# A change to a kernel

A Trainium2 kernel in raw Bass for eight cores. Each change is traced through the code before it is run; then its result is given, and at the end why.

## The inputs

From the reference program:

~~~python
D_MODEL = 1024
BATCH = 1
SEQ = 512
DEPTH = 1
N_META = 16
N_HEADS = 16
N_KV_HEADS = 4
HEAD_DIM = 64
Q_GROUP = N_HEADS // N_KV_HEADS
WINDOW = 128
BLOCK = 128
SSM_WIDTH = D_MODEL // 2
SSM_GROUP_CH = 16
SSM_GROUPS = SSM_WIDTH // SSM_GROUP_CH
SSM_STATE = 64
N_DIR = 2
DT_MIN = 1e-3
DT_MAX = 1e-1
D_FF = 2816
EPS = 1e-6
NEG = -1e30
ATTN_Q = N_HEADS * HEAD_DIM
ATTN_KV = N_KV_HEADS * HEAD_DIM
SPLITS = [ATTN_Q, ATTN_Q + ATTN_KV, ATTN_Q + 2 * ATTN_KV,
          ATTN_Q + 2 * ATTN_KV + SSM_WIDTH,
          ATTN_Q + 2 * ATTN_KV + SSM_WIDTH + D_MODEL]
IN_COLS = ATTN_Q + 2 * ATTN_KV + SSM_WIDTH + 2 * D_MODEL
kernel_name = "hybrid_s5_swa_macaron_encoder"
~~~

The reference program's inputs, by name, type and shape, before any split over the cores:

~~~text
x: float32 [1, 512, 1024]
meta_tokens: float32 [16, 1024]
ffn1_norm: float32 [1, 1024]
ffn1_w_gate: float32 [1, 1024, 2816]
ffn1_w_up: float32 [1, 1024, 2816]
ffn1_w_down: float32 [1, 2816, 1024]
mix_norm: float32 [1, 1024]
w_in: float32 [1, 1024, 4096]
ssm_lam_re: float32 [1, 2, 32, 64]
ssm_lam_im: float32 [1, 2, 32, 64]
ssm_log_dt: float32 [1, 2, 32]
ssm_b_re: float32 [1, 2, 32, 64, 16]
ssm_b_im: float32 [1, 2, 32, 64, 16]
ssm_c_re: float32 [1, 2, 32, 16, 64]
ssm_c_im: float32 [1, 2, 32, 16, 64]
ssm_d: float32 [1, 512]
ssm_w_glu: float32 [1, 512, 512]
attn_sink: float32 [1, 16]
w_branch_ssm: float32 [1, 512, 1024]
w_branch_attn: float32 [1, 1024, 1024]
w_out: float32 [1, 1024, 1024]
ffn2_norm: float32 [1, 1024]
ffn2_w_gate: float32 [1, 1024, 2816]
ffn2_w_up: float32 [1, 1024, 2816]
ffn2_w_down: float32 [1, 2816, 1024]
final_norm: float32 [1024]
~~~

## The kernel

This version passes the check below. Parts that the changes do not touch are left out, as marked.

~~~python
import math
from contextlib import ExitStack
import numpy as np
import concourse.bass as bass
from concourse import mybir
F32 = mybir.dt.float32
F32R = mybir.dt.float32r
ALU = mybir.AluOpType
ACT = mybir.ActivationFunctionType
AX = mybir.AxisListType
CORES = 8
P = 128
D = 1024
KD = D // P
SEQ, META = 512, 16
T = META + SEQ
OWN = SEQ // CORES
# ... lines 18 to 20 left out
FF = 2816
KF = FF // P
FH = KF // 2
# ... lines 24 to 26 left out
HEADS, KVH, DH, QG = 16, 4, 64, 4
WINDOW = 128
AHEAD = OWN + WINDOW
BLOCKS = (T - WINDOW - AHEAD) // OWN + 1
KEYS = AHEAD + BLOCKS * META + WINDOW
# ... lines 32 to 34 left out
SSM = GROUPS * CH
# ... lines 36 to 38 left out
NCH = T // CHUNK
OCH = OWN // CHUNK
PCH = 72
COL_Q, COL_K, COL_V = 0, HEADS * DH, (HEADS + KVH) * DH
COL_U = (HEADS + 2 * KVH) * DH
COL_GS = COL_U + SSM
COL_GA = COL_GS + D
# ... lines 46 to 50 left out
SLOTS, ADDED, MORE = 4, 3, 6
TILES = HEADS // 2
# ... lines 53 to 61 left out
C_U = 2 * (FH + KD)
C_K = C_U + 2
C_V = C_K + 1
C_Q = C_V + 1
C_GATE = C_Q + 4
C_GLU = C_GATE + 8
C_BA = C_GLU + 1
# ... lines 69 to 86 stand in the diff
    return [(i, c - SSM_AT - SSM_STAGES * i) for i in range(KS) if 0 <= c - SSM_AT - SSM_STAGES * i <= SSM_STAGES]
S_ADDED = SLOTS
S_HI = S_ADDED + ADDED
S_X = S_HI + 2
S_MORE = S_X + 1
S_SCAN = S_MORE + 2
S_KEYS = S_MORE + MORE + 1
N_SLOTS = S_KEYS + 1
OPENED = {S_HI: C_K, S_HI + 1: C_V, S_X: C_V, S_KEYS: C_GLU,
          **{n: C_U - 4 for n in range(S_ADDED, S_HI)}, **{n: C_Q + 7 for n in range(S_MORE, S_SCAN)},
          **{n: C_Q + 9 for n in range(S_SCAN, S_KEYS)}}
def slots():
    slot, before, last = [], [], {}
# ... lines 100 to 104 left out
        before.append(last.get(n, OPENED[n] if n in (S_HI, S_HI + 1, S_X) else None))
        last[n] = free[n] = c
    return slot, before
SLOT, BEFORE = slots()
# ... lines 109 to 121 left out
def after(eng, sem, n):
    if n > 0:
        eng.wait_ge(sem, n)
def build(nc, tokens, key_distance, ssm_mask, ffn1_norm, ffn1_w_gate, ffn1_w_up, ffn1_w_down, mix_norm, w_in,
# ... lines 126 to 128 left out
    with ExitStack() as ctx:
        def sb(name, shape, dt=F32, stack=ctx):
            return stack.enter_context(nc.sbuf_tensor(name, shape, dt))
        def sem(name):
            return ctx.enter_context(nc.semaphore(name))
        with ExitStack() as s0:
            xh = sb("xh", [P, KD, T], F32R, s0)
            xl = sb("xl", [P, KD, T], F32R, s0)
# ... lines 137 to 151 left out
        xn = dist_area[:, 0:KD * OWN].rearrange("p (k n) -> p k n", k=KD)
        sc = over_x(3, KEYS)
        y_row = over_x(2, 4 * P)
        pt = y_row[:, :, 0:KEYS].rearrange("p t (j n) -> p t j n", n=P)
# ... lines 156 to 164 left out
        ident = sb("ident", [P, P])
# ... lines 166 to 190 left out
        PS = ctx.enter_context(nc.psum_tensor("PS", [P, 8, 512], F32))
# ... lines 192 to 230 left out
            kT = sb("kT", [P, 2, T], stack=s2)
# ... lines 232 to 240 left out
        xo = sums[:, 0:KD * OWN].rearrange("p (k n) -> p k n", k=KD)
# ... lines 242 to 245 left out
        with ExitStack() as s2:
# ... lines 247 to 251 left out
            mg = sb("mg", [P, 2, 2, KD // 2, OWN], stack=s2)
            sqo = sb("sqo", [P, KD, OWN], stack=s2)
            yas = sb("yas", [P, KD, OWN], stack=s2)
            f1 = sb("f1", [P, 2, 4 * OWN], stack=s2)
# ... lines 256 to 259 left out
            more = sb("more", [P, MORE - 1, CW], stack=s2)
            ggs = sb("ggs", [P, KF, OWN], stack=s2)
# ... lines 262 to 274 left out
        w_hi, w_lo, chunk_done = sem("w_hi"), sem("w_lo"), sem("chunk_done")
        half_loaded = sem("half_loaded")
        x_tr, x_copied = sem("x_tr"), sem("x_copied")
        norms = [{k: sem(f"{k}_{n}") for k in ("sq_ready", "xh_ready", "sum_ready", "xl_ready", "ssq_mm", "var_ready",
# ... lines 279 to 285 left out
        u_mm, u_ready, k_mm, k_ready, v_ready = (sem(n) for n in ("u_mm", "u_ready", "k_mm", "k_ready", "v_ready"))
# ... lines 287 to 294 left out
        ev_ready, tr_mm, gates_ev, gates_sig = sem("ev_ready"), sem("tr_mm"), sem("gates_ev"), sem("gates_sig")
        (s_mm, biased, negm_ready, exp_done, p_ready, t_mm, pt_act, xk_ready, rk_mm, rk_ready, pv_mm, yas_ready, dist_in) = (
            sem(n) for n in ("s_mm", "biased", "negm_ready", "exp_done", "p_ready", "t_mm", "pt_act", "xk_ready", "rk_mm", "rk_ready",
                             "pv_mm", "yas_ready", "dist_in"))
        glu_sig, ysf_ready, mg_ready = (sem(n) for n in ("glu_sig", "ysf_ready", "mg_ready"))
        own = [{k: sem(f"own_{k}_{n}") for k in ("sq_ready", "ssq_mm", "var_ready", "rstd_ready", "xn_ready")}
               for n in (2, 3)]
        silu2, gg2 = sem("silu2"), sem("gg2")
# ... lines 303 to 305 left out
        def tile(t):
            return slice(t * P, min((t + 1) * P, T))
        def x_bank(k):
            return k + 1 if k < KD - 1 else 2
        def pair_of(bank):
            return PS[:, bank:bank + 2, 0:HALF]
        def in_halves(row):
            return row.rearrange("p (a n) -> p a n", a=2)
        def ssm_banks(c):
            part = c % (FH + KD)
            if part >= FH:
                return [2, 3, 6, 7]
            first = 4 * (1 - (c // (FH + KD) * FH + part) % 2)
            return [first, first + 1, first + 2, first + 3]
# ... lines 320 to 326 stand in the diff
        def of_keys(row):
            blocks = row[..., AHEAD:KEYS - WINDOW].rearrange("p (b n) -> p b n", n=META)
            return row[..., 0:AHEAD], blocks, row[..., KEYS - WINDOW:KEYS]
        def words(c):
            return FH * P if c < C_U and c % (FH + KD) >= FH else CW
# ... lines 332 to 335 left out
        def raw(c):
            n = SLOT[c]
            if n < S_ADDED:
                return ring[:, n]
            if n < S_HI:
                return added[:, n - S_ADDED] if n < S_HI - 1 else prm_slot
            if n < S_X:
                return wh_slot[:, n - S_HI]
            if n < S_MORE:
                return x_slot[:]
            if n == S_KEYS:
                return keys_slot[:]
            return more_in[:, (n - S_MORE) // 2] if n in (S_MORE, S_SCAN) else more[:, n - S_MORE - (1 if n < S_SCAN else 2)]
# ... lines 349 to 356 left out
        def kview(w):
            return w.rearrange("(k p) n -> p k n", p=P)
        @block.sync
        def _(sp):
            def weight_chunk(c, parts, first_half=None):
                if BEFORE[c] is not None:
                    sp.wait_ge(chunk_done, BEFORE[c] + 1)
                elif S_ADDED <= SLOT[c] < S_HI:
                    all_kept(sp)
                elif S_MORE <= SLOT[c] < S_SCAN:
                    sp.wait_ge(sin_mm, 2 * KS)
                elif S_SCAN <= SLOT[c] < S_KEYS:
                    sp.wait_ge(y_mm, KS)
                elif SLOT[c] == S_KEYS:
                    sp.wait_ge(pv_mm, TILES)
                if first_half is not None:
                    sp.dma_start(*first_half).then_inc(half_loaded, 16)
                for dst, src in parts:
                    sp.dma_start(dst, src).then_inc(w_loaded[SLOT[c]], LOAD // len(parts))
                if c == DIST_AFTER:
                    for b in (0, 1):
                        for dst, src in zip(of_keys(dist[b * OWN:(b + 1) * OWN, :]), key_pieces(key_distance)):
                            sp.dma_start(dst, src).then_inc(dist_in, 16)
            def cols_of(c, first, n, w, k0, nk, col):
                return (raw(c)[:, first:first + nk * n].rearrange("p (k n) -> p k n", k=nk),
                        kview(w)[:, k0:k0 + nk, col:col + n])
            for half in (0, 1):
                cols = slice(half * D // 2, (half + 1) * D // 2)
                sp.dma_start(x_nat[0:REST, FULL, cols], tokens[FULL * P:T, cols]).then_inc(x_loaded[half], 16)
                sp.dma_start(x_nat[:, 0:FULL, cols], tokens[0:FULL * P, cols].rearrange("(t p) n -> p t n", p=P)
                             ).then_inc(x_loaded[half], 16)
            for half in (0, 1):
                for f in range(half * FH, (half + 1) * FH):
                    c = c_up(f)
                    parts = [cols_of(c, 0, P, ffn1_w_gate[0], 0, KD, f * P),
                             cols_of(c, KD * P, P, ffn1_w_up[0], 0, KD, f * P)]
                    if c == 0:
                        weight_chunk(c, parts[1:], parts[0])
                    else:
                        weight_chunk(c, parts)
                for m in range(KD):
                    c = c_down(half, m)
                    weight_chunk(c, [cols_of(c, 0, P, ffn1_w_down[0], half * FH, 6, m * P),
# ... lines 400 to 439 stand in the diff
                    weight_chunk(c, [cols_of(c, 0, D, ffn2_w_down[0], 2 * j, 2, 0)])
                else:
                    weight_chunk(c, [cols_of(c, D, D, ffn2_w_down[0], 2 * j + 1, 1, 0)],
                                 cols_of(c, 0, D, ffn2_w_down[0], 2 * j, 1, 0))
            for h, part in enumerate(HALVES):
                sp.wait_ge(own[1]["xn_ready"], h + 1)
                sp.dma_start(out.rearrange("k p n -> p k n")[:, part], xn[:, part]).then_inc(stored, 16)
            sp.wait_ge(stored, 32)
        @block.gpsimd
        def _(pool):
# ... lines 450 to 498 left out
            def token_rstd(n):
                pool.wait_ge(norms[n]["var_ready"], 1)
                pool.tensor_tensor(rcol[:, 0:FULL + 1], var[:], expo[:].to_broadcast([P, FULL + 1]), ALU.pow
                                   ).then_inc(norms[n]["rcol_ready"], 1)
# ... lines 503 to 513 left out
            for k in range(KD):
                pool.wait_ge(norms[0]["sq_ready"], k + 1)
# ... lines 516 to 614 left out
            pool.wait_ge(chunk_done, C_U)
# ... lines 616 to 626 left out
            pool.wait_ge(chunk_done, C_V + 1)
# ... lines 628 to 644 left out
        def _(pe):
            def chunk_ready(c):
                if c < C_Q:
                    pe.wait_ge(w_hi, c + 2)
                    pe.wait_ge(w_lo, c + 2)
                else:
# ... lines 651 to 661 stand in the diff
                                            xt[:, k, a * HALF:(a + 1) * HALF],
                                            start=k == 0 and n == 0, stop=k == nk - 1 and n == 2)
# ... lines 664 to 675 stand in the diff
                for j in range(4):
                    o = TR_COL[b] + j * OWN
                    for h in (0, 1):
                        cols = slice((2 * j + h) * OWN, (2 * j + h + 1) * OWN)
                        ins = pe.matmul(PS[half_of(h), TR_BANK[b], o:o + OWN], ev[:, b % 2, cols], fold[:], start=True, stop=True)
                ins.then_inc(tr_mm, 1)
            def sum_squares(n):
                s = norms[n]
                pe.wait_ge(s["sum_ready"], KD + 1)
                for t in range(FULL + 1):
                    cols = tile(t)
# ... lines 687 to 705 left out
            def ssm_kernels(c):
                banks = ssm_banks(c)
# ... lines 708 to 720 left out
            def ssm_lags(c, h):
                banks = ssm_banks(c)
# ... lines 723 to 739 left out
            def up_chunk(f):
# ... lines 741 to 751 left out
                if f == 1:
                    pe.wait_ge(norms[0]["var_ready"], 1)
# ... lines 754 to 773 left out
                def beside(step):
# ... lines 775 to 779 left out
                if f == 1:
                    pe.wait_ge(norms[0]["rstd_ready"], 1)
                stand(4 * b + 2, c, KD, KD, xh, xl, beside=beside).then_inc(chunk_done, 1)
            def down_chunk(half, m):
# ... lines 784 to 791 left out
                def beside(step):
# ... lines 793 to 798 left out
                stand(down_bank(half, m), c, 0, FH, gh, gl, gl_ready if m == 0 else None, half * FH, beside
                      ).then_inc(chunk_done, 1)
# ... lines 801 to 820 left out
            for j in (0, 1):
                c = C_U + j
                chunk_ready(c)
                for t in (0, 1):
                    bt = 2 * j + t
# ... lines 826 to 832 stand in the diff
                    if bt == 1:
                        spread_rstd(1)
                        pe.wait_ge(norms[1]["rstd_ready"], 1)
# ... lines 836 to 842 stand in the diff
                back = slice(T - WINDOW, T)
                of_hi, of_lo = ((xh[:, :, 0:P], xl[:, :, 0:P]), xk, (xh[:, :, back], xl[:, :, back]))[t]
                for k in range(KD):
                    for n, (xt, w) in enumerate(((of_hi, hi(C_V)), (of_hi, left(C_V)), (of_lo, hi(C_V)))):
                        ins = pe.matmul(PS[:, bank, o:o + nv], xt[:, k, :],
# ... lines 848 to 866 stand in the diff
                pe.wait_ge(u_in[i // 2], 16 * CHUNK)
                after(pe, sin_ev, 6 * i)
                for ri, bank in ((0, 6), (1, 0)):
                    for g in range(GB):
                        for part in (F, B):
                            ins = pe.matmul(PS[part, bank + g // 4, (g % 4) * NCH:(g % 4 + 1) * NCH],
                                            w1b[par][:, ri, g, part], U[:, i * GB + g, :], start=True, stop=True)
                    ins.then_inc(sin_mm, 1)
            def ssm_output(i):
                par = i % 2
                pe.wait_ge(toep_in[par], 16 * (i // 2 + 1))
                pe.wait_ge(u_own_ready, 1)
                for h in (0, 1):
                    four = slice(4 * h, 4 * h + 4)
                    q = 2 * par + h
                    pe.matmul(PS[q * 32:(q + 1) * 32, Y_BANK[i // 2], :],
                              u_own[:, i * GB + 4 * h:i * GB + 4 * h + 4, :].rearrange("p g k -> p (g k)"),
                              toep[:, par, four, :].rearrange("p g n -> p (g n)"), start=True, stop=True)
                if i == 0:
                    pe.wait_ge(q_ready, 2)
                pe.wait_ge(c_paired, i + 1)
                pe.wait_ge(ahead_ready, i + 1)
                for m in (0, 1):
                    for n, c in enumerate((0, 0, 1, 2)):
                        for j in range(GB // 2):
                            ins = pe.matmul(PS[2 * CH * j:2 * CH * (j + 1), 4, i * OWN:(i + 1) * OWN],
                                            c_pair[:, c, j, m:m + 2, :].rearrange("p q c -> p (q c)"),
                                            W[:, n, 2 * j + m].rearrange("p t k -> p (t k)"),
                                            start=m == 0 and n == 0, stop=m == 1 and n == 3)
                ins.then_inc(y_mm, 1)
            def turn_y(n):
                pe.wait_ge(y_rows, n + 1)
                for t in range(CHUNK):
                    for h in (0, 1):
                        o = PS[h * OWN:(h + 1) * OWN, 5, n * P:(n + 1) * P].rearrange("p (r t k) -> p r t k", r=2, t=CHUNK)
                        ins = pe.matmul(o[:, :, t, :], y_row[:, n, t * 4 * CH:(t + 1) * 4 * CH], row_pick[:, h::2, :],
                                        start=True, stop=True)
                ins.then_inc(y_turned, 1)
            def scores(t):
                a, b, rp = t // 4, t // 2 % 2, t % 2
                part = slice(b * DH, (b + 1) * DH)
                if t == 0:
                    pe.wait_ge(sin_ev, 6 * KS)
                after(pe, biased, t - 3)
                q = qT[part, a, 2 * rp:2 * rp + 2, :].rearrange("p r n -> p (r n)")
                for dst, keys in zip(of_keys(PS[:, score_bank(t), 0:KEYS]), key_pieces(kT[part, a])):
                    ins = pe.matmul(dst, q, keys, start=True, stop=True)
                ins.then_inc(s_mm, 1)
            def turn_probs(t):
# ... lines 916 to 922 stand in the diff
                if t == 0:
                    pe.wait_ge(y_ev, 2)
                pe.wait_ge(pt_act, t + 1)
                dims = slice((2 * a + b) * DH, (2 * a + b + 1) * DH)
                for j in range(KTILES):
                    for r in (0, 1):
                        own = slice(r * OWN, (r + 1) * OWN)
                        ins = pe.matmul(PS[own, 4, t * OWN:(t + 1) * OWN], vt[:, j, dims], pt[:, t % 2, j, own],
# ... lines 931 to 934 left out
            ssm_input(0)
            chunk_ready(C_V)
            pe.wait_ge(k_ready, 2)
            pe.wait_ge(xk_ready, 1)
            for n, row in enumerate((rk, rstd_b[0:1, T - WINDOW:T])):
                ins = pe.matmul(PS[:, 5, 256 + n:257 + n], row, ones[0:1, 0:1], start=True, stop=True)
            ins.then_inc(rk_mm, 1)
            for t in range(KTILES):
                ins = value_tile(t)
# ... lines 944 to 986 stand in the diff
                    chunk_ready(C_GLU)
                    stream(ACC_BANK[B_GLU], C_GLU, lambda j: z[:, j * OWN:(j + 1) * OWN], KS, True, True
                           ).then_inc(chunk_done, 1)
                turn_probs(t)
            values(TILES - 1)
# ... lines 992 to 1048 stand in the diff
                                 start=j == 0, stop=j == KF // 2 - 1)
            for j in range(KF // 2 - 1):
                pe.wait_ge(gg2, j // 2 + 1)
                chunk_ready(C_DOWN2 + j)
                for n in (0, 1):
                    down_part(j, 0, n)
# ... lines 1055 to 1063 stand in the diff
            chunk_ready(C_END - 1)
            down_part(last, 1, 0).then_inc(down2_half, 1)
            down_part(last, 1, 1).then_inc(chunk_done, 1)
            for n in (0, 1):
                turn(B_DOWN2 + n)
            for h, part in enumerate(HALVES):
                pe.wait_ge(own[1]["sq_ready"], h + 1)
                for k in range(part.start, part.stop):
                    ins = pe.matmul(PS[0:OWN, 5, 0:1], sqo[:, k, :], ones[:, 0:1], start=k == 0, stop=k == KD - 1)
            ins.then_inc(own[1]["ssq_mm"], 1)
            pe.wait_ge(own[1]["rstd_ready"], 1)
# ... lines 1075 to 1077 left out
        def _(act):
            def tn(k):
                return prm[:, k]
            def split_hi(c):
                after(act, chunk_done, c - 1)
                act.wait_ge(w_loaded[SLOT[c]], LOAD * FILLS[c])
                act.activation(hi(c)[:, 0:words(c)], raw(c)[:, 0:words(c)], ACT.Copy).then_inc(w_hi, 1)
            def evacuate(b):
                if b == B_DOWN2:
                    act.wait_ge(down2_half, 1)
                else:
                    act.wait_ge(chunk_done, BLOCK_END[b] + 1)
                after(act, tr_mm, b - 1)
                dst, src = ev[:, b % 2], PS[:, ACC_BANK[b], :]
                if b < B_GATE:
                    dst = dst.rearrange("p (r b d) -> p r b d", b=2, r=QG)
                    src = src.rearrange("p (b r d) -> p r b d", b=2, r=QG)
                act.activation(dst, src, ACT.Copy).then_inc(ev_ready, 1)
            def norm_hi(n, k, ready, count):
                act.wait_ge(ready, count)
                act.activation(xh[:, k, :], hT[:, k, :], ACT.Copy, scale=gains[:, n, k:k + 1]
                               ).then_inc(norms[n]["xh_ready"], 1)
# ... lines 1100 to 1103 left out
            def rstd_out(n):
                act.wait_ge(norms[n]["bcast_mm"], 1)
                act.activation(rstd_b[:, 0:FULL * P], PS[:, 6, :], ACT.Copy)
                act.activation(rstd_b[:, FULL * P:T], PS[:, 7, 0:REST], ACT.Copy).then_inc(norms[n]["rstd_ready"], 1)
            def ssm_kernels(c, stages):
                banks = ssm_banks(c)
                for i, stage in ssm_slots(c):
# ... lines 1111 to 1116 left out
                    if stage == 4:
                        act.wait_ge(w1t_mm, i + 1)
                        after(act, w1_kept, 16 * i)
                        for ri in (0, 1):
                            act.activation(w1[:, ri].rearrange("p (a g) n -> p a (g n)", a=2),
                                           PS[:, banks[2 * ri]:banks[2 * ri] + 2, :], ACT.Copy).then_inc(w1_ev, 1)
                    if stage == 6:
                        act.wait_ge(lag_mm, i + 1)
                        after(act, lag0_ready, i)
                        act.activation(lag0, PS[:, banks[2], 0:P], ACT.Copy).then_inc(lag_ev, 1)
# ... lines 1127 to 1219 left out
            def state_inputs(i):
                after(act, sx_ready, i - 1)
                for ri, bank in ((0, 6), (1, 0)):
                    act.wait_ge(sin_mm, 2 * i + ri + 1)
                    def src(part):
                        return PS[part, bank:bank + 2, 0:4 * NCH].rearrange("p a (g k) -> p a g k", g=4)
                    def dst(part, cols):
                        return sin_[part, i % 2, ri, :, cols].rearrange("p (a g) k -> p a g k", a=2)
                    act.activation(dst(F, slice(0, NCH - OCH)), src(F)[:, :, :, OCH:NCH], ACT.Copy).then_inc(sin_ev, 1)
                    act.activation(dst(F, slice(NCH - OCH, NCH)), src(F)[:, :, :, 0:OCH], ACT.Copy).then_inc(sin_ev, 1)
                    act.activation(dst(B, slice(None, None, -1)), src(B), ACT.Copy).then_inc(sin_ev, 1)
            def queries(a):
                act.wait_ge(tr_mm, a + 1)
                act.activation(qT[:, a].rearrange("p r n -> p (r n)"), PS[:, 4, TR_COL[a]:TR_COL[a] + QG * OWN], ACT.Copy,
                               scale=DH ** -0.5).then_inc(q_ready, 1)
            def gates_out(n):
                act.wait_ge(tr_mm, B_GATE + n + 1)
                act.activation(gsig[:, 4 * n:4 * (n + 1), :].rearrange("p m n -> p (m n)"),
                               PS[:, TR_BANK[B_GATE + n], 0:4 * OWN], ACT.Copy).then_inc(gates_ev, 1)
            def y_out(n):
# ... lines 1240 to 1246 left out
                act.activation(y1[:, n * P:(n + 1) * P], PS[:, 4, n * P:(n + 1) * P], ACT.Copy).then_inc(y_ev, 1)
# ... lines 1248 to 1252 left out
            def values_out():
                act.wait_ge(rk_mm, 1)
                act.wait_ge(chunk_done, C_V + 1)
                act.activation(rcol[:, FULL + 1:FULL + 3], PS[:, 5, 256:258], ACT.Copy).then_inc(rk_ready, 1)
                act.wait_ge(rk_ready, 1)
                for t in range(KTILES):
                    bank, o = value_at(t)
                    ins = act.activation(vt[:, t, :], PS[:, bank, o:o + KVH * DH], ACT.Copy, scale=value_rstd(t))
                ins.then_inc(v_ready, 1)
            state_inputs(0)
# ... lines 1263 to 1292 stand in the diff
                if t == TILES - 1:
                    evacuate(B_GLU)
            act.wait_ge(pv_mm, TILES)
            act.activation(yas[:], PS[:, 4, :].rearrange("p (m n) -> p m n", m=KD), ACT.Copy).then_inc(yas_ready, 1)
            act.wait_ge(tr_mm, B_GLU + 1)
            act.activation(sig[:].rearrange("p b n -> p (b n)"), PS[:, 5, KS * OWN:2 * KS * OWN], ACT.Sigmoid).then_inc(glu_sig, 1)
# ... lines 1299 to 1309 stand in the diff
        def _(ve):
            link = Chain(ve, dve_chain)
            def as_f32(ap):
                return ap.bitcast(F32)
            def tt(o, x0, x1, op):
# ... lines 1315 to 1328 left out
            def norm_start(n):
                ve.memset(ssum, 0.0).then_inc(norms[n]["sum_ready"], 1)
            def norm_step(n, k):
# ... lines 1332 to 1338 left out
                ve.scalar_tensor_tensor(out=xl[:, k, :], in0=hT[:, k, :], scalar=gains[:, n, k:k + 1],
                                        in1=as_f32(xh[:, k, :]), op0=ALU.mult, op1=ALU.subtract
                                        ).then_inc(s["xl_ready"], 1)
# ... lines 1342 to 1384 left out
            def own_lag0(i):
                ve.wait_ge(lag_ev, i + 1)
                after(ve, toep_kept, 16 * CHUNK * i)
                own = tmp[:, 0, 0:P]
# ... lines 1389 to 1582 left out
            for i in range(KS):
                scan(i)
                if i == 0:
                    ve.wait_ge(chunk_done, C_V + 1)
# ... lines 1587 to 1592 left out
            def maxima(t):
                ve.wait_ge(s_mm, t + 1)
# ... lines 1595 to 1603 left out
            def normalised(t):
# ... lines 1605 to 1607 left out
                ve.tensor_scalar(sc[:, t % 3], sc[:, t % 3], den[:, t:t + 1], None, ALU.mult).then_inc(p_ready, 1)
# ... lines 1609 to 1632 left out
            for h in (0, 1):
                ve.wait_ge(tr_mm, B_BS + h + 1)
# ... lines 1635 to 1637 left out
                ve.tensor_tensor(mg[:, h, 0], mg[:, h, 0], mg[:, h, 1], ALU.add).then_inc(mg_ready, 1)
# ... lines 1639 to 1642 left out
            def own_var(n, tokens_in):
                ve.wait_ge(own[n]["ssq_mm"], 1)
                ve.tensor_scalar(var_o[0:tokens_in], PS[0:tokens_in, 5, 0:1], 1.0 / D, EPS, ALU.mult, ALU.add
                                 ).then_inc(own[n]["var_ready"], 1)
            for h, part in enumerate(HALVES):
                ve.wait_ge(tr_mm, B_OUT + h + 1)
                link(ve.tensor_tensor(h_own[:, part], h_own[:, part],
                                      PS[:, 4 + h, 0:4 * OWN].rearrange("p (m n) -> p m n", m=KD // 2), ALU.add))
                own_gained(0, part).then_inc(own[0]["xn_ready"], 1)
# ... lines 1652 to 1664 stand in the diff
                ve.wait_ge(tr_mm, b - 1)
                ve.wait_ge(own[0]["rstd_ready"], 1)
# ... lines 1667 to 1675 stand in the diff
                                             in0=PS[:, 6 + h, 0:4 * OWN].rearrange("p (m n) -> p m n", m=KD // 2),
                                             op0=ALU.mult, op1=ALU.add))
                ve.tensor_tensor(sqo[:, part], h_own[:, part], h_own[:, part], ALU.mult).then_inc(own[1]["sq_ready"], 1)
            for part in HALVES:
                link(own_gained(1, part))
            own_var(1, OWN)
            ve.wait_ge(bcast_o_mm, 1)
            for part in HALVES:
                ve.tensor_tensor(xn[:, part], xn[:, part], PS[:, 4, 0:OWN].unsqueeze(1).to_broadcast([P, KD // 2, OWN]),
                                 ALU.mult).then_inc(own[1]["xn_ready"], 1)
# ... lines 1686 to 1689 left out
def key_distances(core):
    first = META + OWN * core
# ... lines 1692 to 1694 left out
def scan_mask(core):
    first = META + OWN * core
    later = first + CHUNK * np.arange(OCH, NCH) < T
    rows = np.ones((2, NCH), np.float32)
    rows[0, 0:NCH - OCH] = ~later
    rows[1, 0:NCH - OCH] = later[::-1]
    return np.repeat(rows, STATE, axis=0)
def kernel(**inputs):
# ... lines 1703 to 1709 left out
    for core in range(CORES):
        first = META + OWN * core
# ... lines 1712 to 1722 left out
~~~

## The check

Each version is built for the chip and then run in the instruction-level simulator with its race detector on. The run must end, and the outputs must be finite and agree with the reference within bounds. A version can fail by a data race, a semaphore race, a deadlock, NaN or inf, wrong values, a read of memory that it has not written, or a refusal by the build. The simulator fills memory that was never written with NaN and refuses most reads of bytes that still belong to an earlier tile.

## Change 1, to the kernel above

~~~diff
--- before.py
+++ after.py
@@ -69,18 +69,23 @@
 C_BS = C_BA + 4
 C_OUT = C_BS + 2
 C_UP2 = C_OUT + 4
-UP2 = FF // 256
-WIDE = UP2 // 2
-C_DOWN2 = C_UP2 + 2 * UP2
+REM = FF - 2 * D
+C_DOWN2 = C_UP2 + 24
 C_END = C_DOWN2 + KF // 2
 B_Q, B_GATE, B_GLU, B_BA, B_BS, B_OUT, B_UP2 = 0, 2, 6, 7, 9, 11, 13
+UP2 = 11
+PAIRS = 6
 B_DOWN2 = B_UP2 + UP2
-ACC_BANK = [2, 3, 3, 3, 3, 3, 3, 1, 2, 3, 0, 1, 2] + [j % 2 for j in range(UP2)] + [2, 3]
-TR_BANK = [4, 4, 3, 3, 3, 3, 5, 6, 7, 6, 7, 4, 5] + [4 + j % 2 for j in range(UP2)] + [6, 7]
-BLOCK_END = ([C_Q + 2 * n + 1 for n in range(6)] + [C_GLU, C_BA + 1, C_BA + 3, C_BS, C_BS + 1, C_OUT + 2, C_OUT + 3]
-             + [C_UP2 + 2 * j + 1 for j in range(UP2)] + [C_END - 1] * 2)
-Y_BANK = [5, 2]
+ACC_BANK = [2, 3, 2, 3, 2, 3, 3, 1, 2, 3, 0, 1, 2] + [0, 1, 2, 3] * 2 + [0, 2, 1] + [0, 3]
+TR_BANK = [4, 4, 2, 3, 2, 3, 5, 6, 7, 6, 7, 4, 5] + [4, 5, 6, 7] * 2 + [4, 6, 5] + [6, 7]
+BLOCK_END = ([C_Q + 3] * 2 + [C_GATE + 3] * 2 + [C_GATE + 7] * 2 + [C_GLU] + [C_BA + 3] * 2 + [C_BS, C_BS + 1]
+             + [C_OUT + 3] * 2 + [C_UP2 + c for c in (3, 3, 7, 7, 11, 11, 15, 15, 19, 23, 23)] + [C_END - 1] * 2)
+Y_BANK = [5, 7]
 TR_COL = [0, 256, 0, 0, 0, 0, 256, 256, 256, 0, 0, 0, 0] + [0] * UP2 + [0, 0]
+def gate_block(p):
+    return B_UP2 + (4 * (p // 2) + p % 2, 8, 10)[max(0, p - 3)]
+def up_block(p):
+    return B_UP2 + (4 * (p // 2) + p % 2 + 2, 9, 10)[max(0, p - 3)]
 SSM_AT, SSM_STAGES = 6, 7
 MADE = [*range(1, KS), 0]
 def ssm_slots(c):
@@ -320,7 +325,7 @@
         def down_bank(half, m):
             return 4 * ((m + 1 + half) % 2)
         def score_bank(t):
-            return (0, 6, 1, 7)[t % 4]
+            return (0, 6, 1)[t % 3]
         def key_pieces(row):
             blocks = row[..., AHEAD:AHEAD + BLOCKS * OWN].rearrange("p (b n) -> p b n", n=OWN)[:, :, 0:META]
             return row[..., 0:AHEAD], blocks, row[..., T - WINDOW:T]
@@ -400,40 +405,31 @@
                                      cols_of(c, 6 * P, P, ffn1_w_down[0], half * FH + 6, FH - 6, m * P)])
             win = w_in[0]
             def own_weights(c):
-                n, k = (c - C_Q) // 2, (c - C_Q) % 2
-                weight_chunk(c, [cols_of(c, 0, 512, win, 4 * k, 4, (COL_Q, COL_Q + 512, COL_GS, COL_GS + 512, COL_GA,
-                                                                   COL_GA + 512)[n])])
+                n, k = (c - C_Q) // 4, (c - C_Q) % 4
+                weight_chunk(c, [cols_of(c, 0, D, win, 2 * k, 2, (COL_Q, COL_GS, COL_GA)[n])])
             for j in (0, 1):
                 c = C_U + j
-                weight_chunk(c, [cols_of(c, t * KD * P, P, win, 0, KD, COL_U + (2 * j + t) * P) for t in (0, 1)])
+                weight_chunk(c, [cols_of(c, 0, 2 * P, win, 0, KD, COL_U + 2 * j * P)])
                 if j == 0:
                     for c in range(C_Q, C_Q + ADDED):
                         own_weights(c)
-            weight_chunk(C_K, [cols_of(C_K, a * KD * P, P, win, 0, KD, COL_K + a * P) for a in (0, 1)])
+            weight_chunk(C_K, [cols_of(C_K, 0, 2 * P, win, 0, KD, COL_K)])
             weight_chunk(C_V, [cols_of(C_V, 0, KVH * DH, win, 0, KD, COL_V)])
             for c in range(C_Q + ADDED, C_GLU):
                 own_weights(c)
             weight_chunk(C_GLU, [cols_of(C_GLU, 0, SSM, ssm_w_glu[0], 0, KS, 0)])
-            for n in (0, 1):
-                for a in (0, 1):
-                    c = C_BA + 2 * n + a
-                    weight_chunk(c, [cols_of(c, 0, 512, w_branch_attn[0], 4 * a, 4, n * 512)])
+            for k in range(4):
+                weight_chunk(C_BA + k, [cols_of(C_BA + k, 0, D, w_branch_attn[0], 2 * k, 2, 0)])
             for n in (0, 1):
                 c = C_BS + n
                 weight_chunk(c, [cols_of(c, 0, 512, w_branch_ssm[0], 0, KS, n * 512)])
-            for k in (0, 1):
-                for n in (0, 1):
-                    c = C_OUT + 2 * k + n
-                    weight_chunk(c, [cols_of(c, 0, 512, w_out[0], 4 * k, 4, n * 512)])
-            for j in range(UP2 - 1):
-                for k in (0, 1):
-                    c = C_UP2 + 2 * j + k
-                    weight_chunk(c, [cols_of(c, 0, 512, (ffn2_w_gate[0], ffn2_w_up[0])[j % 2], 4 * k, 4, j // 2 * 512)])
-            for k in (0, 1):
-                c = C_UP2 + 2 * (UP2 - 1) + k
-                rows = raw(c).rearrange("p (k q n) -> p k q n", k=4, q=2)
-                weight_chunk(c, [(rows[:, :, q, :], kview(w)[:, 4 * k:4 * k + 4, WIDE * 512:FF])
-                                 for q, w in enumerate((ffn2_w_gate[0], ffn2_w_up[0]))])
+            for k in range(4):
+                weight_chunk(C_OUT + k, [cols_of(C_OUT + k, 0, D, w_out[0], 2 * k, 2, 0)])
+            for n in range(6):
+                for k in range(4):
+                    c = C_UP2 + 4 * n + k
+                    weight_chunk(c, [cols_of(c, 0, D if n < 4 else REM, (ffn2_w_gate[0], ffn2_w_up[0])[n % 2], 2 * k, 2,
+                                             n // 2 * D)])
             for j in range(KF // 2):
                 c = C_DOWN2 + j
                 if c < C_END - 1:
@@ -651,11 +647,11 @@
                     pe.wait_ge(w_loaded[SLOT[c]], LOAD * FILLS[c])
             def half_of(k):
                 return slice(k % 2 * OWN, (k % 2 + 1) * OWN)
-            def stand(bank, c, t0, nk, x_hi, x_lo, ready=None, from_k=0, beside=None):
+            def stand(bank, c, t0, nk, x_hi, x_lo, ready=None, from_k=0, beside=None, every=1):
                 for k in range(nk):
                     if ready is not None:
                         pe.wait_ge(ready, from_k + k + 1)
-                    cols = slice((t0 + k) * P, (t0 + k + 1) * P)
+                    cols = slice((t0 + every * k) * P, (t0 + every * k + 1) * P)
                     for n, (w, xt) in enumerate(((hi(c), x_hi), (hi(c), x_lo), (left(c), x_hi))):
                         for a in (0, 1):
                             ins = pe.matmul(PS[:, bank + a, 0:HALF], w[:, cols],
@@ -664,12 +660,18 @@
                         if beside is not None and 3 * k + n < 3 * nk - 1:
                             beside(3 * k + n)
                 return ins
-            def stream(bank, c, x, nk, first, last, turned_between=None):
+            def stream(bank, c, x, nk, first, last):
                 for k in range(nk):
-                    if turned_between is not None and k == nk // 2:
-                        turn(turned_between)
                     ins = pe.matmul(PS[half_of(k), bank, :], x(k), raw(c)[:, k * 512:(k + 1) * 512],
                                     start=first and k < 2, stop=last and k >= nk - 2)
+                return ins
+            def wide(banks, c, x, k0, width=D, to=0):
+                for n, bank in enumerate(banks):
+                    cols = slice(n * 512, min((n + 1) * 512, width))
+                    o = to if cols.stop - cols.start < 512 else 0
+                    for k in (0, 1):
+                        ins = pe.matmul(PS[half_of(k), bank, o:o + cols.stop - cols.start], x(2 * k0 + k),
+                                        raw(c)[:, k * width + cols.start:k * width + cols.stop], start=k0 == 0, stop=k0 == 3)
                 return ins
             def turn(b):
                 pe.wait_ge(ev_ready, b + 1)
@@ -826,7 +828,7 @@
                     if bt == 2:
                         pe.wait_ge(norms[1]["ssq_mm"], 1)
                         pe.wait_ge(norms[1]["var_ready"], 1)
-                    stand(2 * bt, c, t * KD, KD, xh, xl, norms[1]["xl_ready"] if bt == 0 else None
+                    stand(2 * bt, c, t, KD, xh, xl, norms[1]["xl_ready"] if bt == 0 else None, every=2
                           ).then_inc(chunk_done if t else u_mm, 1)
                     if bt == 0:
                         sum_squares(1)
@@ -836,7 +838,7 @@
             chunk_ready(C_K)
             for a in (0, 1):
                 pe.wait_ge(u_ready, a + 1)
-                stand(2 * a, C_K, a * KD, KD, xh, xl).then_inc(chunk_done if a else k_mm, 1)
+                stand(2 * a, C_K, a, KD, xh, xl, every=2).then_inc(chunk_done if a else k_mm, 1)
             nv = KVH * DH
             def value_tile(t):
                 bank, o = value_at(t)
@@ -848,19 +850,19 @@
                                         w[:, k * nv:(k + 1) * nv], start=k == 0 and n == 0, stop=k == KD - 1 and n == 2)
                 return ins
             def turn_own(n):
+                if n == 0:
+                    pe.wait_ge(v_ready, 1)
                 if n == 1:
                     pe.wait_ge(q_ready, 1)
                 turn(B_Q + n)
             def own_chunk(n, k):
-                c = C_Q + 2 * n + k
+                c, b = C_Q + 4 * n + k, B_Q + 2 * n
                 chunk_ready(c)
-                if k == 0:
-                    if n == 1:
-                        pe.wait_ge(v_ready, 1)
-                    if n == 2:
-                        pe.wait_ge(ev_ready, B_Q + 2)
-                    after(pe, gates_ev, n - 2)
-                stream(ACC_BANK[B_Q + n], c, lambda j: xo[:, 4 * k + j, :], 4, k == 0, k == 1).then_inc(chunk_done, 1)
+                if k == 0 and n == 1:
+                    pe.wait_ge(ev_ready, B_Q + 2)
+                if k == 0 and n == 2:
+                    pe.wait_ge(gates_ev, 2)
+                wide(ACC_BANK[b:b + 2], c, lambda j: xo[:, j, :], k).then_inc(chunk_done, 1)
             def ssm_input(i):
                 par = i % 2
                 after(pe, w1_in[par], 16 * ((i + 1) // 2))
@@ -916,7 +918,7 @@
                 pe.wait_ge(p_ready, t + 1)
                 after(pe, pt_act, t)
                 for j in range(KTILES):
-                    ins = pe.transpose(PS[:, 2, tile(j)], sc[:, t % 3, tile(j)], ident[:])
+                    ins = pe.transpose(PS[:, 7, tile(j)], sc[:, t % 3, tile(j)], ident[:])
                 ins.then_inc(t_mm, 1)
             def values(t):
                 a, b = t // 4, t // 2 % 2
@@ -944,43 +946,39 @@
             ins.then_inc(chunk_done, 1)
             pe.wait_ge(xo_ready, 1)
             ssm_input(1)
-            own_chunk(0, 0)
-            own_chunk(0, 1)
+            for k in range(4):
+                own_chunk(0, k)
+            ssm_input(2)
+            turn_own(0)
             own_chunk(1, 0)
-            turn_own(0)
+            turn_own(1)
             own_chunk(1, 1)
-            ssm_input(2)
-            turn_own(1)
-            own_chunk(2, 0)
-            own_chunk(2, 1)
             ssm_output(0)
+            ssm_input(3)
+            own_chunk(1, 2)
+            own_chunk(1, 3)
+            ssm_output(1)
             turn_own(2)
-            ssm_input(3)
-            own_chunk(3, 0)
-            own_chunk(3, 1)
-            ssm_output(1)
             turn_own(3)
-            own_chunk(4, 0)
-            own_chunk(4, 1)
-            ssm_output(2)
             scores(0)
             scores(1)
-            turn_own(4)
+            own_chunk(2, 0)
+            ssm_output(2)
             scores(2)
-            scores(3)
+            own_chunk(2, 1)
             turn_y(0)
             ssm_output(3)
             for t in range(TILES):
-                if t + 4 < TILES:
-                    scores(t + 4)
+                if t == 0:
+                    turn_y(1)
+                if t + 3 < TILES:
+                    scores(t + 3)
                 if t:
                     values(t - 1)
-                else:
-                    turn_y(1)
                 if t < 2:
-                    own_chunk(5, t)
-                if t == 2:
-                    turn_own(5)
+                    own_chunk(2, 2 + t)
+                if t in (2, 3):
+                    turn_own(2 + t)
                 if t == TILES - 2:
                     pe.wait_ge(z_ready, 1)
                     pe.wait_ge(gates_ev, 4)
@@ -992,57 +990,54 @@
             turn(B_GLU)
             pe.wait_ge(yas_ready, 1)
             pe.wait_ge(biased, TILES)
-            for n in (0, 1):
-                b = B_BA + n
-                for a in (0, 1):
-                    c = C_BA + 2 * n + a
-                    chunk_ready(c)
-                    stream(ACC_BANK[b], c, lambda j: yas[:, a * QG + j, :], QG, a == 0, a == 1).then_inc(chunk_done, 1)
-                    if n == 1 and a == 0:
-                        turn(b - 1)
+            for k in range(4):
+                chunk_ready(C_BA + k)
+                wide(ACC_BANK[B_BA:B_BA + 2], C_BA + k, lambda j: yas[:, j, :], k).then_inc(chunk_done, 1)
             pe.wait_ge(ysf_ready, 1)
             for n in (0, 1):
                 b = B_BS + n
                 chunk_ready(C_BS + n)
                 stream(ACC_BANK[b], C_BS + n, lambda j: ysf[:, j, :], KS, True, True).then_inc(chunk_done, 1)
-                if n == 0:
-                    turn(b - 1)
-                    turn(b)
-            for k in (0, 1):
-                pe.wait_ge(mg_ready, k + 1)
-                for n in (0, 1):
-                    c = C_OUT + 2 * k + n
-                    chunk_ready(c)
-                    stream(ACC_BANK[B_OUT + n], c, lambda j: mg[:, k, 0, j, :], 4, k == 0, k == 1,
-                           B_OUT if k == 1 and n == 1 else None).then_inc(chunk_done, 1)
-                    if k == 0 and n == 0:
-                        turn(B_BS + 1)
+                turn(B_BA + n)
+            turn(B_BS)
+            for k in range(4):
+                pe.wait_ge(mg_ready, k // 2 + 1)
+                chunk_ready(C_OUT + k)
+                wide(ACC_BANK[B_OUT:B_OUT + 2], C_OUT + k, lambda j: mg[:, j // 4, 0, j % 4, :], k).then_inc(chunk_done, 1)
+                if k == 0:
+                    turn(B_BS + 1)
+            turn(B_OUT)
             turn(B_OUT + 1)
             def up_sum_squares():
                 pe.wait_ge(own[0]["sq_ready"], 1)
                 for a in (0, 1):
                     ins = pe.matmul(PS[a * OWN:(a + 1) * OWN, 5, 0:1], ssq_o[:], ones[:, 0:1], start=True, stop=True)
                 ins.then_inc(own[0]["ssq_mm"], 1)
-            def turn_up(j):
-                if j % 2 == 0:
-                    after(pe, silu2, j // 2)
-                else:
-                    after(pe, gg2, j // 2)
-                turn(B_UP2 + j)
-            for j in range(UP2):
-                b = B_UP2 + j
-                for k in (0, 1):
-                    c = C_UP2 + 2 * j + k
+            def turn_gate(p):
+                after(pe, silu2, p - 1 if p < 5 else p - 1)
+                turn(gate_block(p))
+            def turn_up(p):
+                after(pe, gg2, p - 1)
+                turn(up_block(p))
+            for n in range(6):
+                b = B_UP2 + (2 * n if n < 4 else 4 + n)
+                banks = ACC_BANK[b:b + 2] if n < 4 else (ACC_BANK[b], ACC_BANK[B_UP2 + UP2 - 1])
+                for k in range(4):
+                    c = C_UP2 + 4 * n + k
                     chunk_ready(c)
-                    if k == 0 and j >= 2:
-                        pe.wait_ge(ev_ready, b - 1)
-                    if j == 0:
-                        pe.wait_ge(own[0]["xn_ready"], k + 1)
-                    stream(ACC_BANK[b], c, lambda i: xn[:, 4 * k + i, :], 4, k == 0, k == 1).then_inc(chunk_done, 1)
-                    if k == 0 and j == 1:
+                    if k == 0 and n >= 2:
+                        pe.wait_ge(ev_ready, (B_UP2 + 2, B_UP2 + 4, B_UP2 + 6, B_UP2 + 8)[n - 2])
+                    if n == 0 and k % 2 == 0:
+                        pe.wait_ge(own[0]["xn_ready"], k // 2 + 1)
+                    wide(banks, c, lambda i: xn[:, i, :], k, D if n < 4 else REM, n % 2 * 256).then_inc(chunk_done, 1)
+                    if n == 0 and k == 2:
                         up_sum_squares()
-                    if j and k == (1 if j == 1 else 0):
-                        turn_up(j - 1)
+                    if k < 2 and n in (1, 3):
+                        turn_gate(n - 1 + k)
+                    if k < 2 and n in (2, 4):
+                        turn_up(n - 2 + k)
+                    if k == 0 and n == 5:
+                        turn_gate(4)
             def down_part(j, k, n):
                 return pe.matmul(PS[half_of(k), ACC_BANK[B_DOWN2 + n], :], ggs[:, 2 * j + k, :],
                                  raw(C_DOWN2 + j)[:, k * D + n * 512:k * D + (n + 1) * 512],
@@ -1055,9 +1050,11 @@
                     ins = down_part(j, 1, n)
                 ins.then_inc(chunk_done, 1)
                 if j == 0:
-                    turn_up(UP2 - 1)
+                    turn_up(4)
+                if j == 1:
+                    turn_gate(5)
             last = KF // 2 - 1
-            pe.wait_ge(gg2, WIDE + 1)
+            pe.wait_ge(gg2, PAIRS)
             pe.wait_ge(half_loaded, 32)
             down_part(last, 0, 0)
             down_part(last, 0, 1)
@@ -1263,30 +1260,29 @@
             values_out()
             state_inputs(1)
             evacuate(B_Q)
+            evacuate(B_Q + 1)
             queries(0)
-            evacuate(B_Q + 1)
             state_inputs(2)
             queries(1)
+            state_inputs(3)
             evacuate(B_GATE)
-            gates_out(0)
-            state_inputs(3)
             evacuate(B_GATE + 1)
             y_out(0)
+            gates_out(0)
             gates_out(1)
-            evacuate(B_GATE + 2)
             exps(0)
-            gates_out(2)
             y_out(1)
             for t in range(TILES):
                 if t + 1 < TILES:
                     exps(t + 1)
                 if t == 2:
+                    evacuate(B_GATE + 2)
                     evacuate(B_GATE + 3)
-                if t == 3:
-                    gates_out(3)
+                if t in (3, 4):
+                    gates_out(t - 1)
                 act.wait_ge(t_mm, t + 1)
                 after(act, pv_mm, t - 1)
-                act.activation(pt[:, t % 2].rearrange("p j n -> p (j n)"), PS[:, 2, 0:KEYS], ACT.Copy).then_inc(pt_act, 1)
+                act.activation(pt[:, t % 2].rearrange("p j n -> p (j n)"), PS[:, 7, 0:KEYS], ACT.Copy).then_inc(pt_act, 1)
                 if t == 1:
                     act.wait_ge(gelu_arg, 1)
                     act.activation(arg[:], arg[:], ACT.Exp, scale=-GELU_SCALE).then_inc(gelu_exp, 1)
@@ -1299,11 +1295,11 @@
             act.activation(gsig, gsig, ACT.Sigmoid).then_inc(gates_sig, 1)
             for b in (B_BA, B_BA + 1, B_BS, B_BS + 1, B_OUT, B_OUT + 1):
                 evacuate(b)
-            for j in range(WIDE + 1):
-                act.wait_ge(tr_mm, B_UP2 + 2 * j + 1)
-                after(act, gg2, j - 1)
-                gate = slice(0, 4 * OWN if j < WIDE else 2 * OWN)
-                act.activation(f1[:, j % 2, gate], PS[:, TR_BANK[B_UP2 + 2 * j], gate], ACT.Silu).then_inc(silu2, 1)
+            for p in range(PAIRS):
+                act.wait_ge(tr_mm, gate_block(p) + 1)
+                after(act, gg2, p - 1)
+                gate = slice(0, 4 * OWN if p < PAIRS - 1 else 2 * OWN)
+                act.activation(f1[:, p % 2, gate], PS[:, TR_BANK[gate_block(p)], gate], ACT.Silu).then_inc(silu2, 1)
             for n in (0, 1):
                 evacuate(B_DOWN2 + n)
         @block.vector
@@ -1652,13 +1648,13 @@
             link(ve.tensor_tensor(sqo[:], h_own[:], h_own[:], ALU.mult))
             ve.tensor_reduce(ssq_o[:], sqo[:].rearrange("p k n -> p n k"), AX.X, ALU.add).then_inc(own[0]["sq_ready"], 1)
             own_var(0, PAIR)
-            def gate_up(j):
-                n = 4 if j < WIDE else 2
-                up = (B_UP2 + 2 * j + 1, slice(0, 4 * OWN)) if j < WIDE else (B_UP2 + 2 * j, slice(2 * OWN, 4 * OWN))
-                ve.wait_ge(silu2, j + 1)
-                ve.wait_ge(tr_mm, up[0] + 1)
-                ve.tensor_tensor(ggs[:, 4 * j:4 * j + n].rearrange("p m n -> p (m n)"), f1[:, j % 2, 0:n * OWN],
-                                 PS[:, TR_BANK[up[0]], up[1]], ALU.mult).then_inc(gg2, 1)
+            def gate_up(p):
+                n = 4 if p < PAIRS - 1 else 2
+                up = slice(0, 4 * OWN) if p < PAIRS - 1 else slice(2 * OWN, 4 * OWN)
+                ve.wait_ge(silu2, p + 1)
+                ve.wait_ge(tr_mm, up_block(p) + 1)
+                ve.tensor_tensor(ggs[:, 4 * p:4 * p + n].rearrange("p m n -> p (m n)"), f1[:, p % 2, 0:n * OWN],
+                                 PS[:, TR_BANK[up_block(p)], up], ALU.mult).then_inc(gg2, 1)
             def evacuate(j):
                 b = B_UP2 + j
                 ve.wait_ge(chunk_done, BLOCK_END[b] + 1)
@@ -1667,9 +1663,11 @@
                 ve.tensor_scalar(ev[:, b % 2], PS[:, ACC_BANK[b], :], rstd_o[:, 0:1], None, ALU.mult).then_inc(ev_ready, 1)
             for j in range(UP2):
                 evacuate(j)
-                if j and j % 2 == 0:
-                    gate_up(j // 2 - 1)
-            gate_up(WIDE)
+                if j in (5, 9):
+                    gate_up((j - 5) // 2)
+                    gate_up((j - 5) // 2 + 1)
+            gate_up(4)
+            gate_up(5)
             for h, part in enumerate(HALVES):
                 ve.wait_ge(tr_mm, B_DOWN2 + h + 1)
                 link(ve.scalar_tensor_tensor(out=h_own[:, part], in1=h_own[:, part], scalar=0.5,
~~~

### Trace

1. The hunks in order.
- Constants: `C_DOWN2 = C_UP2 + 24`, REM = 2816 - 2048 = 768. `ACC_BANK`, `TR_BANK`, `BLOCK_END` and `Y_BANK` are rewritten, and `gate_block` and `up_block` are new.
- `score_bank` goes from four banks to (0, 6, 1).
- Loads become two k rows by 1024 columns. U and K become one 256-column part.
- `stand` gains `every`. `stream` loses its turn. `wide` is new.
- `turn_own` takes over the `v_ready` wait, and `own_chunk` gets new ev and gates waits.
- Probability transposes move from bank 2 to bank 7, in PE and in ACT.
- The PE order around ssm, scores and gates changes, as do the BA, BS, OUT and UP2 loops.
- ACT order, the silu loop, `gate_up` and the VectorE evacuation order follow.

2. Shapes. A wide chunk holds 2*1024 = 2048 words, as 4*512 did. The REM chunks hold 1536. The last column is 2048+768 = 2816. U is stored as (k n) with n = 256, so row k, part t lies at (t+2k)*128. `(t0 + every * k) * P` gives that with `t0=t`, `every=2`. K is the same with a = 0, 1. One part increments by LOAD instead of two by LOAD/2, so the total is unchanged.

3. Accumulation in `wide`. For k0 = 0, k = 0 starts partitions 0-63 and k = 1 starts 64-127, which are different quadrants. k0 = 1..3 add and k0 = 3 stops. Operands 2*k0+k run 0..7. For n = 4 the second piece is 256 columns at 0. For n = 5 it sits at 256 of the same bank 1. Does the start at n = 5 ruin the gate half? The Trainium skill's PSUM page says first_mm clears bits, not data, and the n = 4 group is already complete, so the half survives.

4. Tables. UP2 blocks 13..23 accumulate in 0,1,2,3,0,1,2,3,0,2,1. `gate_block` gives 13,14,17,18,21,23 and `up_block` gives 15,16,19,20,22,23. PE turns 13,14 (n=1), 15,16 (n=2), 17,18 (n=3), 19,20 (n=4), 21 (n=5), 22 (down j=0), 23 (j=1). Since `tr_mm` counts turns, this unbroken order matters, and it holds.

5. UP2 bank reuse.
- n=2 overwrites 0,1 after `ev_ready` 15. n=3 overwrites 2,3 after 17.
- n=4 overwrites 0,1 after 19. n=5 overwrites 2 after 21.
- Down uses 0 and 3: block 21 was evacuated before `turn_gate(4)`, and block 20 earlier.
- Turn banks: block 17 into 4 after silu2 1, 18 into 5 after 2, 21 into 4 after 3, 23 into 5 after 4.
- 19 goes into 6 after gg2 1, 20 into 7 after 2, 22 into 6 after 3. Each count is the reader of the old contents.
- Down turns into 6,7 follow `pe.wait_ge(gg2, PAIRS)`.

6. UP2 deadlock. VectorE evacuates 0..5 (the fifth needs tr_mm 17, reached at n=2, k=1), then gate_up(0),(1) need silu2 2 and tr_mm 17. Evacuations 6..9 need tr_mm 18..21, reached by n=4, k=1. gate_up(2),(3) need silu2 4 and tr_mm 21. Evacuation 10 needs 22, which `turn_gate(4)` gives. gate_up(4) needs turn 22 and gate_up(5) needs 23, at down j=0 and j=1. PE there waits for gg2 1 and 3 and silu2 4, all reachable. Down j reads ggs 2j, 2j+1 under gg2 j//2+1, which matches four tiles per pair.

7. BA, BS, OUT. BA uses 1,2 after `biased` 8. BS uses 3,0. OUT uses 1,2 after both BA turns, hence after their evacuation. Turns run 7,8,9,10,11,12. OUT k = 0,1 read mg half 0 under mg_ready 1, and k = 2,3 need 2, whose turn of BS+1 is issued at k = 0. No cycle appears.

8. Does `own_chunk(0, 0)`, now filling bank 3 too, hit unread values? `v_ready` is waited only in `turn_own(0)`. `value_at` is left out. `ssm_input(0)` fills 6,7,0,1 before the values, and the rk matmuls use bank 5 at 256. Three 256-column tiles fit banks 4 and 5 beside it, which is also where `turn_own(0)` (bank 4) would need the wait. The printed lines do not show a conflict, but this stays partly open. The K results in 2,3 are covered by `k_ready` 2.

9. Gates. `own_chunk(1,0)` waits ev_ready 2. Turns 2,3 write their own accumulation banks 2,3 after evacuation. `own_chunk(2,0)` waits gates_ev 2. ACT reaches those after `y_out(0)`, and ssm_output(0),(1) are issued before. Turns 4,5 at t = 2,3 match ACT's evacuations at t = 2 and gates_out(2),(3) at t = 3,4. GLU in bank 3 waits gates_ev 4. ssm_input(3) still precedes chunk C_Q+6 and ssm_output(3) still follows C_Q+9, so the loader's sin_mm and y_mm waits keep their places.

10. Bank 7. ssm_output(2) writes it after scores(0) waited `sin_ev` 24, so ssm_input(3)'s data was read. turn_probs(0) writes it after turn_y(1) waited y_rows 2.

11. Scores. scores(t) now overwrites tile t-3, which needs biased t-2, yet `after(pe, biased, t - 3)` still stands. Is there another order?
- scores(3), bank 0: PE has passed y_rows 2. ACT runs exps(0) before y_out(1), and exps(0) presumably needs VectorE's negated maximum of tile 0, after its bias read. The y_out lines are left out.
- scores(4), bank 6, needs biased 2. It follows turn_probs(0), which waited p_ready 1. If VectorE does maxima(1) before normalised(0), biased is already 2.
- scores(7), bank 6, needs biased 5 and follows turn_probs(3), p_ready 4: the same lead of one.

The VectorE loop is left out. Three `sc` slots and ACT's exps(t+1) before copy t fit maxima one tile ahead, and VectorE's queue is FIFO. The own wait is too weak, but the transitive chain would carry the order.

12. Weighing. Layouts, turn order, UP2 reuse and loader positions agree. The riskiest new access is scores(t+3) into a three-bank rotation, closed from scores(4) on through turn_probs's `pe.wait_ge(p_ready, t + 1)` and the VectorE order. Second is bank 3 before `v_ready`. If either hidden order differs, the failure would be a data race on PSUM. The forecast leans to a pass, with that race as the alternative.

Verdict before the run: it passes the check (chance of passing: 66 in 100).

### Result

The version failed with a data race.

~~~text
RaceCondition: Single-core race (core 0)
READ(kT) without proper synchronization with prior op WRITE(more) that updates w_loaded16 to 32, but this READ only waited on w_loaded16 >= 0. The prior op is SDMA packets on HWDGE queue of SP (qSPDynamicHW) engines 0,1,2,3,4,5,6,7,8,9,10,11,12,13,14,15 (#116 on engine 0).
Prior Instruction I-239 :  SP DMACopy wait:S[y_mm]>=4 out=[dt.float32@more_set+8192:[[10240, 128], [1024, 2], [1, 1024]]] in=[dt.float32@in_ffn2_w_gate_set+2162688:[[2816, 128], [360448, 2], [1, 1024]]] queue=qSPDynamicHW mode=Copy oob_is_err=True cce_op=AluOpType.bypass single_packet=False ant_dge_precooked=True  update:S[w_loaded16]+=32
Current Instruction I-5270 :  PE Matmult out=[dt.float32@PS_set:[[4096, 128], [1, 192]]] in=[dt.float32@kT_set+67584:[[1056, 64], [1, 192]], dt.float32@x_area_set+410752:[[6400, 64], [1, 128]]] start_tensor_calc=True stop_tensor_calc=True tile_size=(64, 128) tile_position=(64, 0) 
~~~

## Trying a fix

Current instruction I-5270 reads `kT` from partition 64 (67584 / 1056) into `PS` bank 0: `scores(3)`. Prior instruction I-239 fills slot 16, `more[:, 4]` (8192 / 2048), with rows from 768 of `ffn2_w_gate`, chunk `C_UP2 + 3`, after `y_mm` 4. The two buffers evidently share bytes. Previously `scores(3)` preceded `ssm_output(3)`, so `y_mm` 4 covered it; deleting that call and starting the loop at `scores(t + 3)` put it behind `ssm_output(3)`. The load must also follow the `kT` reads. A wait for `s_mm` at TILES covers all of them; moving `scores(3)` back would make `ssm_output(3)` wait on tile 0's bias. A related slip: three score banks need `biased` t - 2, but `scores` still waits t - 3.

~~~diff
--- before.py
+++ after.py
@@ -373,4 +373,5 @@
                 elif S_SCAN <= SLOT[c] < S_KEYS:
                     sp.wait_ge(y_mm, KS)
+                    sp.wait_ge(s_mm, TILES)
                 elif SLOT[c] == S_KEYS:
                     sp.wait_ge(pv_mm, TILES)
@@ -910,5 +911,5 @@
                 if t == 0:
                     pe.wait_ge(sin_ev, 6 * KS)
-                after(pe, biased, t - 3)
+                after(pe, biased, t - 2)
                 q = qT[part, a, 2 * rp:2 * rp + 2, :].rearrange("p r n -> p (r n)")
                 for dst, keys in zip(of_keys(PS[:, score_bank(t), 0:KEYS]), key_pieces(kT[part, a])):
~~~

All `kT` reads now finish before any slot from `S_SCAN` to below `S_KEYS` is filled. `scores(7)` stands at t = 4 and needs no chunk beyond C_Q + 11, so the load wait closes no visible cycle. At step t the bias wait asks for t + 1, exactly what the old order asked. Risks are a late `DIST_AFTER`, which could deadlock, and another PSUM race or bank reuse that the first fault hid. A pass is somewhat more likely. Chance of passing: 72 in 100.

The patched version passed the check.

The run confirms that the added waits clear the reported race without a deadlock; the patched version was not run on a chip. `s_mm` at TILES adds more order than needed: the reported read needs four tiles, and the old order passed with `scores(4)` to `scores(7)` behind `y_mm` 4. The first loads of the slots from `S_SCAN` to `S_KEYS - 1` can no longer run beside the later score tiles. The body of `slots` and the value of `DIST_AFTER` are left out, so that the new load wait closes no cycle rests on the run and not on the printed lines. The `biased` hunk was not tested alone.

## Why change 1 failed

The rule is that a wait covers only work ordered before the increments it counts. By the Trainium skill's TensorE page, matmuls complete in program order. So `y_mm` at 4 protected `scores(3)` while that call stood ahead of `ssm_output(3)`, and says nothing of it behind.

A chip could be harmed too: SP and PE are independent queues, so weights can replace keys before the read and give wrong scores (not run).

The trace in hindsight. Step 9 went wrong: "so the loader's sin_mm and y_mm waits keep their places". It compared those waits only with the `ssm_input` and `ssm_output` calls and with chunk positions, as if `y_mm` guarded only what the ssm code reads. Step 11 did trace `scores(3)` to its new place, but asked only about PSUM bank 0, not about its operand `kT`. Step 12 repeated the error when it counted "loader positions" among the things that agree.

The printed code gave the clue. `kT` is allocated with `stack=s2`, and `more` with `stack=s2` after a fresh `with ExitStack() as s2:`, so reuse of bytes had to be suspected.

The data race named as the alternative was a different one, on PSUM. The patched version tightens the `biased` wait together with the load wait, so its pass does not show whether the weak wait would have failed. The late `v_ready` wait stands unchanged there and the run reports nothing of it, which does not prove that order on a chip.

To carry over. When a change moves a read later than an instruction whose semaphore a loader waits on, list every buffer of an earlier stack that the load may overwrite. Check that the read still precedes that increment, or that another wait, direct or through other engines, orders the load after the read. The same holds for a write to such a buffer.
